# A change to a kernel

A Trainium2 kernel in Tile. Each change is traced through the code before it is run; then its result is given, and at the end why.

## The inputs

From the reference program:

~~~python
D_MODEL = 2048
BATCH = 1
SEQ = 256
DEPTH = 2
HEAD_DIM = 128
N_MIX_HEADS = D_MODEL // HEAD_DIM
N_MIXERS = 4
GROUP_HEADS = N_MIX_HEADS // N_MIXERS
GROUP_W = GROUP_HEADS * HEAD_DIM
MIX_W = N_MIXERS * GROUP_W
BLOCK_Q = 128
ROPE_THETA = 500000.0
FOX_HEADS = GROUP_HEADS
MLA_HEADS = GROUP_HEADS
MLA_Q_RANK = 384
MLA_KV_RANK = 256
MLA_NOPE = 128
MLA_ROPE = 64
MLA_V = 128
SGU_GROUPS = GROUP_HEADS
SGU_CH = HEAD_DIM
SGU_CHUNK = 128
DIFF_HEADS = GROUP_HEADS
DIFF_D = HEAD_DIM // 2
DIFF_ROT = DIFF_D // 4
MEM_LEN = 256
CROSS_HEADS = 4
CROSS_HEAD_DIM = 128
CROSS_W = CROSS_HEADS * CROSS_HEAD_DIM
FFN_HIDDEN = ((8 * D_MODEL // 3 + 255) // 256) * 256
EPS = 1e-6
IN_SIZES = (GROUP_W, GROUP_W, GROUP_W, FOX_HEADS,
            MLA_Q_RANK, MLA_KV_RANK, MLA_ROPE,
            2 * GROUP_W,
            GROUP_W, GROUP_W, GROUP_W)
N_IN = 3 * GROUP_W + FOX_HEADS + MLA_Q_RANK + MLA_KV_RANK + MLA_ROPE + 2 * GROUP_W + 3 * GROUP_W
F32 = jnp.float32
~~~

The reference program's inputs, by name, type and shape:

~~~text
x: float32 [1, 256, 2048]
mem: float32 [1, 256, 2048]
positions: int32 [1, 256]
g_mix: float32 [2, 2048]
w_in: float32 [2, 2048, 4804]
b_f: float32 [2, 4]
g_cq: float32 [2, 384]
g_ckv: float32 [2, 256]
w_uq: float32 [2, 384, 768]
w_ukv: float32 [2, 256, 1024]
sgu_ln_g: float32 [2, 512]
sgu_ln_b: float32 [2, 512]
w_s: float32 [2, 4, 128, 128]
b_s: float32 [2, 4, 128]
lam_q1: float32 [2, 64]
lam_k1: float32 [2, 64]
lam_q2: float32 [2, 64]
lam_k2: float32 [2, 64]
g_diff: float32 [2, 128]
w_o: float32 [2, 2048, 2048]
g_mem: float32 [2048]
g_cross: float32 [2, 2048]
w_cq: float32 [2, 2048, 512]
w_ck: float32 [2, 2048, 512]
w_cv: float32 [2, 2048, 512]
w_co: float32 [2, 512, 2048]
g_ffn: float32 [2, 2048]
w_gate: float32 [2, 2048, 5632]
w_up: float32 [2, 2048, 5632]
w_down: float32 [2, 5632, 2048]
g_final: float32 [2048]
~~~

## The kernel

This version passes the check below. Parts that the changes do not touch are left out, as marked.

~~~python
import math
from collections import deque
from contextlib import ExitStack
import numpy as np
import concourse.bass as bass
import concourse.tile as tile
from concourse import mybir
from concourse.masks import make_identity
F32 = mybir.dt.float32
F32R = mybir.dt.float32r
I32 = mybir.dt.int32
AF = mybir.ActivationFunctionType
ALU = mybir.AluOpType
AX = mybir.AxisListType
PSUM = bass.MemoryType.PSUM
P = 128
T = 2
S = T * P
D = 2048
L = 2
EPS = 1e-6
NC = 4
NEG = -3.0e38
FFN = 5632
NCH = FFN // 512
COLS = dict(
# ... lines 27 to 29 left out
SLOTS = 21
AHEAD = 3
LEAD = 8
O_ORDER = [4, 5, 6, 7, 12, 13, 14, 15, 0, 1, 2, 3, 8, 9, 10, 11]
RAWS = 4
POOLED = ("wco", "wo", "cq", "fk", "fv")
PI_LO = float(np.nextafter(np.float32(np.pi), np.float32(0)))
MAGIC = 1.5 * 2.0 ** 23
def _two_pi_parts():
    def cut(v, bits):
        m, e = math.frexp(v)
        return math.ldexp(math.floor(m * 2 ** bits), e - bits)
    c1 = cut(2 * math.pi, 12)
    c2 = cut(2 * math.pi - c1, 12)
    c3 = float(np.float32(2 * math.pi - c1 - c2))
    return c1, c2, c3
def _freqs():
    f = [500000.0 ** (-i / r) for r in (64, 16) for i in range(0, r, 2)]
    return np.broadcast_to(np.array(f, np.float64).astype(np.float32), (P, 40)).copy()
class Task:
    def __init__(self, gen, deps=()):
        self.gen, self.done, self.deps = gen, False, deps
    def step(self):
        if not self.done:
            try:
                next(self.gen)
            except StopIteration:
                self.done = True
    def drain(self):
        for t in self.deps:
            t.drain()
        while not self.done:
            self.step()
class Until:
    def __init__(self, task, cond):
        self.task, self.cond = task, cond
    def drain(self):
        while not self.cond():
            self.task.step()
class Split:
    def __init__(self, n):
        self.parts, self.tasks, self.lazy = [None] * n, [[] for _ in range(n)], None
        self.late = None
    def prepare(self, k):
        if self.lazy is not None:
            self.lazy[k].drain()
    def need(self, k):
        for t in self.tasks[k // 4]:
            t.drain()
        if self.late is not None and k >= 2:
            self.late.drain()
    def hi(self, k):
        return self.parts[k // 4][0][:, k % 4, :]
    def lo(self, k):
        return self.parts[k // 4][1][:, k % 4, :]
class Group:
    def __init__(self, name, blocks, ncols, xs, turned, done, ks=None, last=False, begin=None, hold=0):
        self.name, self.blocks, self.ncols, self.xs, self.turned, self.done = name, blocks, ncols, xs, turned, done
        self.ks = list(range(sum(k for _, k in blocks))) if ks is None else ks
        self.last, self.begin, self.hold = last, begin, hold
        self.ps = None
class Unit:
    def __init__(self, group, block, k0, n, i):
        self.group, self.block, self.k0, self.n, self.i = group, block, k0, n, i
class Block:
    def __init__(self, src, cols):
        self.src, self.cols, self.raw = src, cols, None
class Kernel:
    def __init__(self, ctx, tc, a, out):
        self.tc, self.nc, self.a, self.out = tc, tc.nc, a, out
        pool = lambda n, b, **k: ctx.enter_context(tc.tile_pool(name=n, bufs=b, **k))
        self.const = pool("const", 1)
        self.xpool = pool("xpool", 1)
        self.raw = pool("raw", RAWS)
        self.whl = pool("whl", 5)
        self.slots = pool("slots", SLOTS)
# ... lines 106 to 111 left out
    def slot(self, name, dtype=F32, shape=(P, 4, 256)):
        return self.slots.tile(list(shape), dtype, tag="slot", name=name)
    def split_tile(self, name):
        return (self.slot(name + "_hi", F32R), self.slot(name + "_lo", F32R))
    def bank(self, name):
        return self.psa.tile([P, 512], F32, tag="att", name=name)
    def tbank(self, name):
        return self.pst.tile([P, 512], F32, tag="tp", name=name)
    def sm(self, name, n, bufs=None):
        return self.small.tile([P, n], F32, tag=f"sm_{name}", name=name, bufs=bufs)
    def soon(self, gen, deps=()):
        t = Task(gen, deps)
        self.urgent.append(t)
        return t
    def later(self, gen):
        def f():
            yield
            yield from gen
        t = Task(f())
        self.background.append(t)
        return t
    @staticmethod
    def wait(*tasks):
        while not all(t.done for t in tasks):
            yield
    def step(self):
        for t in list(self.urgent):
            t.step()
        self.urgent = [t for t in self.urgent if not t.done]
        for t in list(self.background)[:2]:
            t.step()
        self.background = deque(t for t in self.background if not t.done)
    def high(self, src, hi, scale=None):
        if scale is None:
            self.nc.scalar.copy(hi, src)
        else:
            self.nc.scalar.activation(hi, src, AF.Identity, bias=0.0, scale=scale)
    def low(self, src, hi, lo, scale=None, eng=None):
        if scale is None:
            (eng or self.nc.vector).tensor_tensor(out=lo, in0=src, in1=hi.bitcast(F32), op=ALU.subtract)
        else:
            self.nc.vector.scalar_tensor_tensor(out=lo, in0=src, scalar=scale, in1=hi.bitcast(F32), op0=ALU.mult, op1=ALU.subtract)
    def split(self, src, hi, lo, scale=None, eng=None):
        self.high(src, hi, scale)
        self.low(src, hi, lo, scale, eng)
    def split_turned(self, tv, part, j0, gains):
        n = tv.shape[1]
        for i in range(n):
            self.high(tv[:, i, :], part[0][:, j0 + i, :], gains[:, i : i + 1])
        for i in range(n):
            self.low(tv[:, i, :], part[0][:, j0 + i, :], part[1][:, j0 + i, :], gains[:, i : i + 1])
    def drive(self, groups):
        units, held = [], []
        for g in groups:
            i, own = 0, []
            for src, kper in g.blocks:
                b = Block(src, kper * g.ncols)
                step = 1 if not units and not own else 1024 // g.ncols if g.ncols in (256, 512) else 2
                for k0 in range(0, kper, step):
                    n = min(step, kper - k0)
                    own.append(Unit(g, b, k0, n, i))
                    i += n
            if g.hold:
# ... lines 175 to 179 left out
        for i, u in enumerate(units):
            while ready < min(len(units), i + 1 + AHEAD):
                self.convert(units[ready])
                ready += 1
            if u.i == 0 and u.group.begin is not None:
                u.group.begin()
            if u.group.last and u.i >= len(u.group.ks) - LEAD:
                if u.i == len(u.group.ks) - LEAD:
                    for t in range(T):
                        for v in units[i:]:
                            self.multiply_natural(v, [t])
                        u.group.done(u.group.ps, t)
                continue
            if u.group.turned:
# ... lines 194 to 196 left out
            if u.i + u.n == len(u.group.ks):
                u.group.done(u.group.ps)
            self.step()
    def convert(self, u):
        nc, b, nw = self.nc, u.block, u.n * u.group.ncols
        at = self.blocks_.index(b)
        while self.fetched < min(len(self.blocks_), at + RAWS):
            f = self.blocks_[self.fetched]
            f.raw = self.raw.tile([P, 2048], F32, tag="raw", name="raw")
            if self.fetched in self.with_block:
                for i, c in enumerate(range(0, f.cols, nw // u.n)):
                    self.with_block[self.fetched](i)
                    nc.sync.dma_start(f.raw[:, c : c + nw // u.n], f.src[:, c : c + nw // u.n])
            else:
                nc.sync.dma_start(f.raw[:, : f.cols], f.src)
            self.fetched += 1
        for i in range(u.n):
            u.group.xs.prepare(u.group.ks[u.i + i])
        u.hi = self.whl.tile([P, 1024], F32R, tag="whi", name="whi")
        u.lo = self.whl.tile([P, 1024], F32R, tag="wlo", name="wlo")
        self.split(b.raw[:, u.k0 * u.group.ncols : u.k0 * u.group.ncols + nw], u.hi[:, :nw], u.lo[:, :nw], eng=nc.gpsimd if u.group.name in POOLED and u.i % 4 == 0 else None)
    def operands(self, u):
        g = u.group
        if g.ps is None:
            if g.last:
                g.ps = [self.bank(g.name) for _ in range(T)]
            else:
                w = self.psw.tile([P, 2, 512], F32, tag="w", name=g.name)
                g.ps = [w[:, i, :] for i in range(2)]
        for i in range(u.n):
            g.xs.need(g.ks[u.i + i])
            yield u.i + i, g.ks[u.i + i], u.hi[:, i * g.ncols : (i + 1) * g.ncols], u.lo[:, i * g.ncols : (i + 1) * g.ncols]
    def multiply_natural(self, u, ts):
        g, mm = u.group, self.nc.tensor.matmul
        for i, k, wh, wl in self.operands(u):
            for t in ts:
                o = g.ps[t][:, : g.ncols]
                xh, xl = g.xs.hi(k)[:, t * P : (t + 1) * P], g.xs.lo(k)[:, t * P : (t + 1) * P]
                mm(o, xh, wh, start=(i == 0), stop=False)
                mm(o, xh, wl, start=False, stop=False)
                mm(o, xl, wh, start=False, stop=(i == len(g.ks) - 1))
    def multiply_turned(self, u):
        g, mm = u.group, self.nc.tensor.matmul
        nj = g.ncols // P
        for i, k, wh, wl in self.operands(u):
            for j in range(nj):
                o = g.ps[j // 2][:, (j % 2) * S : (j % 2 + 1) * S]
                end = i == len(g.ks) - 1 and (j % 2 == 1 or j == nj - 1)
                h, l = wh[:, j * P : (j + 1) * P], wl[:, j * P : (j + 1) * P]
                mm(o, h, g.xs.hi(k), start=(i == 0 and j % 2 == 0), stop=False)
                mm(o, h, g.xs.lo(k), start=False, stop=False)
                mm(o, l, g.xs.hi(k), start=False, stop=end)
    def blocks(self, name, l, g=None, kper=4):
        ap = self.a[name][l] if g is None else self.a[name][l, g]
        return [(ap[b], kper) for b in range(ap.shape[0])]
    def power(self, dst, src, n):
        self.nc.gpsimd.tensor_tensor(out=dst, in0=src, in1=self.mhalf[:, :n], op=ALU.pow)
    def rms(self, sumsq, n, width, name):
        v = self.sm(name + "v", n)
        self.nc.vector.tensor_scalar(v[:], sumsq, 1.0 / width, EPS, ALU.mult, ALU.add)
        r = self.sm(name, n)
        self.power(r[:], v[:], n)
        return r
    def square_sum(self, src, acc):
        junk = self.work.tile([P, 512], F32, tag="junk", name="junk", bufs=1)
        self.nc.scalar.activation(junk[:, : src.shape[-1]], src, AF.Square, accum_out=acc)
    def new_norm(self, name):
        stats = self.const.tile([P, T * NC], F32, name=name + "st")
        return Split(NC), stats[:].rearrange("p (t c) -> p t c", t=T)
    def norm_chunk(self, st, c, g, name, early):
        nc, xs, stats, xc = self.nc, st[0], st[1], self.x[c]
        part = xs.parts[c] = self.split_tile(name)
        for t in range(T):
            self.square_sum(xc[:, t, :], stats[:, t, c : c + 1])
        st[4] += 1
        yield
        yield
        if early:
            raw = self.slot("xT")
            yield from self.turn_blocks(xc[:], raw)
        for b in range(2):
            tv = raw[:, 2 * b : 2 * b + 2, :] if early else self.turn(xc, 2 * b, 2, "xT")
            self.split_turned(tv, part, 2 * b, self.gains[:, g, 4 * c + 2 * b : 4 * c + 2 * b + 2])
            yield
    def finish_norm(self, stats, name, res):
        ss = self.sm(name + "ss", T)
        self.nc.vector.tensor_reduce(ss[:], stats[:], AX.X, ALU.add)
        res.append(self.rms(ss[:], T, D, name))
        yield
    def spread(self, r, name, rb):
        nc = self.nc
        dg = self.work.tile([P, S], F32, tag="diag", name="diag", bufs=1)
        for t in range(T):
            nc.vector.tensor_scalar(dg[:, t * P : (t + 1) * P], self.ident[:], r[:, t : t + 1], None, ALU.mult)
        yield
        ps = self.bank(name + "ps")
        nc.tensor.matmul(ps[:, :S], self.ones[:], dg[:], start=True, stop=True)
        nc.scalar.copy(rb[:], ps[:, :S])
    @staticmethod
    def twice(ap):
        return ap.unsqueeze(1).to_broadcast([P, 2, S])
# ... lines 298 to 310 left out
    def times(self, r, scale):
        if scale is None:
            return r
        rs = self.sm("rs", T)
        self.nc.vector.tensor_scalar(rs[:], r[:], scale, None, ALU.mult)
        return rs
    def out_natural(self, ps, lo, n, dst, r=None):
        nc = self.nc
        for t in range(T):
            o, i = dst[:, t, :], ps[t][:, lo : lo + n]
            if r is None:
                nc.scalar.copy(o, i)
            else:
                nc.scalar.mul(o, i, r[:, t : t + 1])
    def turn(self, nat, j0, n, name):
        tp = self.tbank(name)
        for j in range(n):
            for t in range(T):
                self.nc.tensor.transpose(tp[:, j * S + t * P : j * S + (t + 1) * P], nat[:, t, (j0 + j) * P : (j0 + j + 1) * P], self.ident[:])
        return tp[:].rearrange("p (j s) -> p j s", j=2)[:, :n, :]
    def turn_blocks(self, nat, dst, n=4):
        src = nat.rearrange("p t (c b i) -> p t c b i", c=4, b=4)
        for i in range(16):
            a, b = i % 4, i // 4
            o = dst[32 * b : 32 * b + 32].rearrange("p c (t a j) -> p t c a j", t=T, a=4)
            self.nc.vector.transpose(o[:, :, :, a, :], src[32 * a : 32 * a + 32, :, :, b, :])
            if i % n == n - 1:
                yield
    def scores(self, pairs, name="s"):
        ps = self.bank(name)
        first = True
        for q, off, nk in ((1, 0, S), (0, S, P)):
            for n, (x, y) in enumerate(pairs):
                if x.dtype == F32R:
                    nk = S
                self.nc.tensor.matmul(ps[:, off : off + nk], x[:, q * P : (q + 1) * P], y[:, :nk], start=first, stop=(q == 0 and n == len(pairs) - 1))
                first = False
        return ps
    def soft(self, ps, name):
        nc = self.nc
        p = self.work.tile([P, 512], F32, tag="p", name=name + "p", bufs=6)
# ... lines 352 to 362 left out
    def inverse(self, sums):
        inv = self.sm("inv", 2, bufs=4)
        self.nc.vector.reciprocal(inv[:], sums[:])
        return inv
    def normalise(self, p, inv):
        for i, (off, nk) in enumerate(((0, S), (S, P))):
            self.nc.vector.tensor_scalar(p[:, off : off + nk], p[:, off : off + nk], inv[:, i : i + 1], None, ALU.mult)
    def turn_p(self, p, name):
        nc = self.nc
        ps = self.tbank(name)
        nc.tensor.transpose(ps[:, 0:P], p[:, S : S + P], self.ident[:])
        nc.tensor.transpose(ps[:, P : 2 * P], p[:, 0:P], self.ident[:])
        nc.tensor.transpose(ps[:, 2 * P : 3 * P], p[:, P : 2 * P], self.ident[:])
        pt = self.work.tile([P, 384], F32, tag="pt", name=name + "t", bufs=3)
        nc.scalar.copy(pt[:], ps[:, :384])
        return pt
    def attend(self, h, pairs, v, y, name):
# ... lines 380 to 388 left out
        o = self.bank(name + "o")
        nc.tensor.matmul(o[:, 0:S], v[:, 0, h * P : (h + 1) * P], pt[:, 0:S], start=True, stop=False)
        nc.tensor.matmul(o[:, P:S], v[:, 1, h * P : (h + 1) * P], pt[:, S : S + P], start=False, stop=True)
        self.split(o[:, :S], y[0][:, h, :], y[1][:, h, :])
    def attend_diff(self, h, l, dq, dk, dv, on, ss):
        nc = self.nc
        maps = [self.bank("d%ds" % (i + 1)) for i in range(2)]
        for q, off, nk in ((1, 0, S), (0, S, P)):
            for i, ps in enumerate(maps):
                r = slice(64 * i, 64 * i + 64)
                nc.tensor.matmul(ps[:, off : off + nk], dq[r, h, q * P : (q + 1) * P], dk[r, h, :nk], start=(q == 1), stop=(q == 0))
        (p1, s1), (p2, s2) = [self.soft(ps, "d%d" % (i + 1)) for i, ps in enumerate(maps)]
        yield
        yield
        self.normalise(p1, self.inverse(s1))
        c2 = self.sm("c2", 2)
        nc.vector.tensor_scalar(c2[:], self.inverse(s2)[:], self.neglam[:, l : l + 1], None, ALU.mult)
        for i, (off, nk) in enumerate(((0, S), (S, P))):
            nc.vector.scalar_tensor_tensor(out=p1[:, off : off + nk], in0=p2[:, off : off + nk], scalar=c2[:, i : i + 1], in1=p1[:, off : off + nk], op0=ALU.mult, op1=ALU.add)
        yield
        yield
        yield
        pt = self.turn_p(p1, "dpt")
        yield
        yield
        o = self.bank("do")
        hs = slice(h * P, (h + 1) * P)
        nc.tensor.matmul(o[:, 0:P], pt[:, 0:P], dv[:, 0, hs], start=True, stop=False)
        nc.tensor.matmul(o[:, P:S], pt[:, P:S], dv[:, 0, hs], start=False, stop=False)
        nc.tensor.matmul(o[:, P:S], pt[:, S : S + P], dv[:, 1, hs], start=False, stop=True)
        nc.vector.tensor_copy(on[:, :, hs], o[:, :S].rearrange("p (t d) -> p t d", t=T))
        yield
        for t in range(T):
            self.square_sum(on[:, t, hs], ss[:, 4 * t + h : 4 * t + h + 1])
    def finish_diff(self, l, heads, on, ss, y):
        nc = self.nc
        for t in heads:
            t.drain()
        lam_init = 0.8 - 0.6 * math.exp(-0.3 * l)
        rd = self.rms(ss[:], 8, P, "drms")
        nc.gpsimd.tensor_scalar(rd[:], rd[:], 1.0 - lam_init, None, ALU.mult)
        for t in range(T):
            ov = on[:, t, :].rearrange("p (h d) -> p h d", h=4)
            nc.gpsimd.tensor_tensor(out=ov, in0=ov, in1=rd[:, 4 * t : 4 * t + 4].unsqueeze(2).to_broadcast([P, 4, P]), op=ALU.mult)
        yield
        yield
        raw = self.slot("ydT")
        yield from self.turn_blocks(on[:], raw)
        for b in range(2):
            self.split(raw[:, 2 * b : 2 * b + 2, :], y[0][:, 2 * b : 2 * b + 2, :], y[1][:, 2 * b : 2 * b + 2, :], self.gsm[:, l, 5:6])
            yield
    def rope(self, x, heads, width, half, cos, sin):
        eng = self.nc.gpsimd
        xv = x.rearrange("p t (h w) -> p t h w", h=heads)
        tmp = self.slot("rope", shape=(P, 4, T, heads, half))
        x1, x2 = xv[:, :, :, 0:half], xv[:, :, :, half : 2 * half]
        c = cos.unsqueeze(2).to_broadcast([P, T, heads, half])
        s = sin.unsqueeze(2).to_broadcast([P, T, heads, half])
        m = [tmp[:, i] for i in range(4)]
        eng.tensor_tensor(out=m[0], in0=x1, in1=c, op=ALU.mult)
        eng.tensor_tensor(out=m[1], in0=x2, in1=s, op=ALU.mult)
        eng.tensor_tensor(out=m[2], in0=x1, in1=s, op=ALU.mult)
        eng.tensor_tensor(out=m[3], in0=x2, in1=c, op=ALU.mult)
        eng.tensor_tensor(out=x1, in0=m[0], in1=m[1], op=ALU.subtract)
        eng.tensor_tensor(out=x2, in0=m[2], in1=m[3], op=ALU.add)
    def constants(self):
        nc, a, c = self.nc, self.a, self.const
        self.gains = c.tile([P, 7, 16], F32, name="gains")
        nc.scalar.dma_start(self.gains[:], a["gains"])
        self.warm = c.tile([P, 1], F32, name="warm")
        self.ones = c.tile([P, P], F32, name="ones")
        nc.vector.memset(self.ones[:], 1.0)
        self.ident = c.tile([P, P], F32, name="ident")
        make_identity(nc, self.ident[:])
        self.mhalf = c.tile([P, 8], F32, name="mhalf")
        nc.vector.memset(self.mhalf[:], -0.5)
        nc.scalar.copy(self.warm[:], self.ones[:, 0:1])
    def constants_mix(self):
        nc, a, c = self.nc, self.a, self.const
        self.gsm = c.tile([P, L, 6], F32, name="gsm")
        nc.gpsimd.dma_start(self.gsm[:], a["gsm"])
        self.bf = c.tile([P, L * 4], F32, name="bf")
        nc.gpsimd.dma_start(self.bf[:], a["bf"].partition_broadcast(P))
        posi = c.tile([P, T], I32, name="posi")
        nc.gpsimd.dma_start(posi[:], a["pos"])
        fr = c.tile([P, 40], F32, name="fr")
        nc.gpsimd.dma_start(fr[:], a["freqs"])
        lq = self.work.tile([1, L, 4, 64], F32, tag="lq", name="lq", bufs=1)
        nc.gpsimd.dma_start(lq[:].rearrange("p l i d -> p (l i d)"), a["lam"])
        self.mask = c.tile([P, S], F32, name="mask")
        nc.gpsimd.memset(self.mask[:], 0.0)
        nc.gpsimd.affine_select(out=self.mask[:, P:], in_=self.mask[:, P:], compare_op=ALU.is_ge, fill=NEG, base=0, pattern=[[-1, P]], channel_multiplier=1)
        self.upper = c.tile([P, 3 * P], F32, name="upper")
        nc.gpsimd.memset(self.upper[:, 0:P], 0.0)
        nc.gpsimd.memset(self.upper[:, P:], 1.0)
        nc.gpsimd.affine_select(out=self.upper[:, P : 2 * P], in_=self.upper[:, P : 2 * P], compare_op=ALU.is_ge, fill=0.0, base=0, pattern=[[1, P]], channel_multiplier=-1)
        for _ in range(8):
            yield
        self.pick = c.tile([P, 6], F32, name="pick")
        for i in range(4):
            nc.vector.tensor_reduce(self.pick[:, i : i + 1], self.ident[:].rearrange("p (h i) -> p h i", h=4)[:, :, i], AX.X, ALU.add)
        for i in range(2):
            nc.vector.tensor_tensor(out=self.pick[:, 4 + i : 5 + i], in0=self.pick[:, 2 * i : 2 * i + 1], in1=self.pick[:, 2 * i + 1 : 2 * i + 2], op=ALU.add)
        dots = c.tile([1, L, 2], F32, name="dots")
        lj = c.tile([1, 64], F32, name="lj")
        for l in range(L):
            for i in range(2):
                nc.vector.tensor_tensor_reduce(out=lj[:], in0=lq[:, l, 2 * i, :], in1=lq[:, l, 2 * i + 1, :], scale=1.0, scalar=0.0, op0=ALU.mult, op1=ALU.add, accum_out=dots[:, l, i : i + 1])
        ex = c.tile([1, L, 2], F32, name="ex")
        nc.scalar.activation(ex[:], dots[:], AF.Exp)
        yield
        nl = c.tile([1, L], F32, name="nl")
        for l in range(L):
            lam_init = 0.8 - 0.6 * math.exp(-0.3 * l)
            nc.vector.scalar_tensor_tensor(out=nl[:, l : l + 1], in0=ex[:, l, 1:2], scalar=lam_init, in1=ex[:, l, 0:1], op0=ALU.subtract, op1=ALU.subtract)
        yield
        yield
        ps = self.bank("lam")
        nc.tensor.matmul(ps[:, :L], self.ones[0:1, :], nl[:], start=True, stop=True)
        self.neglam = c.tile([P, L], F32, name="neglam")
        nc.scalar.copy(self.neglam[:], ps[:, :L])
        pos = c.tile([P, T], F32, name="pos")
        nc.vector.tensor_copy(pos[:], posi[:])
        ang = c.tile([P, T, 40], F32, name="ang")
        for t in range(T):
            nc.vector.tensor_scalar(ang[:, t, :], fr[:], pos[:, t : t + 1], None, ALU.mult)
        kk = c.tile([P, T, 40], F32, name="kk")
        c1, c2, c3 = _two_pi_parts()
        for f in (2.0 ** 20, 2.0 ** 10, 1.0):
            nc.vector.tensor_scalar(kk[:], ang[:], 1.0 / (2 * math.pi * f), MAGIC, ALU.mult, ALU.add)
            nc.vector.tensor_scalar(kk[:], kk[:], MAGIC, None, ALU.subtract)
            for cc in (c1, c2, c3):
                nc.vector.scalar_tensor_tensor(out=ang[:], in0=kk[:], scalar=-cc * f, in1=ang[:], op0=ALU.mult, op1=ALU.add)
            yield
        nc.vector.tensor_scalar(ang[:], ang[:], PI_LO, -PI_LO, ALU.min, ALU.max)
        self.sin = c.tile([P, T, 40], F32, name="sin")
        self.cos = c.tile([P, T, 40], F32, name="cos")
        nc.vector.scalar_tensor_tensor(out=kk[:], in0=ang[:], scalar=-1.0, in1=ang[:], op0=ALU.mult, op1=ALU.min)
# ... lines 527 to 531 left out
    def latent(self, nat, w, nk, off, l, name, xs):
        nc = self.nc
        ss = self.sm(name + "ss", T)
        for t in range(T):
            self.square_sum(nat[:, t, :], ss[:, t : t + 1])
        rc = self.rms(ss[:], T, w, name + "r")
        for _ in range(3):
# ... lines 539 to 549 left out
    def gates(self, z, rows):
        nc = self.nc
        for _ in range(3):
# ... lines 553 to 559 left out
        lf2 = self.work.tile([P, T, 4, 32], F32, tag="lf2", name="lf2", bufs=1)
# ... lines 561 to 573 left out
        for t in range(T):
            nc.tensor.matmul(cp[:, :S], lf2[:, t].rearrange("p h i -> p (h i)"), self.upper[:, P - t * P : 3 * P - t * P], start=(t == 0), stop=(t == 1))
        part = self.slot("cum", F32R, shape=(P, 2, S))
        self.split(cp[:, :S], part[:, 0, :], part[:, 1, :])
# ... lines 578 to 584 left out
    def diff_operand(self, nat, dst, n):
        self.rope(nat, 8, 64, 8, self.cos[:, :, 32:40], self.sin[:, :, 32:40])
        yield
        yield
        yield from self.turn_blocks(nat, dst, n)
    def mla_rotary(self, qr, qrT, kr, krT):
        nc = self.nc
# ... lines 592 to 603 left out
    def gate_weights(self, l, wsT, bs, lnw):
        nc, a = self.nc, self.a
        nc.gpsimd.dma_start(wsT[:], a["w_sT"][l])
        nc.gpsimd.dma_start(bs[:], a["b_s"][l])
        nc.gpsimd.dma_start(lnw[:].rearrange("p i d -> p (i d)"), a["ln"][l].partition_broadcast(P))
        yield
        yield
        nc.gpsimd.affine_select(out=wsT[:], in_=wsT[:], compare_op=ALU.is_ge, fill=0.0, base=0, pattern=[[0, 4], [1, P]], channel_multiplier=-1)
    def gate_norm(self, v, lnw):
        nc = self.nc
        for t in range(T):
# ... lines 615 to 619 left out
            nc.vector.tensor_scalar(ve[:], mv[:, 1:2], EPS, None, ALU.add)
            rs = self.sm("lnr", 1)
            self.power(rs[:], ve[:], 1)
            yield
            nc.vector.tensor_scalar(v[:, t, :], v[:, t, :], mv[:, 0:1], rs[:], ALU.subtract, ALU.mult)
            nc.gpsimd.tensor_tensor(out=v[:, t, :], in0=v[:, t, :], in1=lnw[:, 0, :], op=ALU.mult)
            nc.gpsimd.tensor_tensor(out=v[:, t, :], in0=v[:, t, :], in1=lnw[:, 1, :], op=ALU.add)
            yield
    def gate_mix(self, u, v, wsT, bs, y):
        nc = self.nc
        for t in range(T):
            mx = self.bank("mx")
            for g in range(4):
                hs = slice(g * P, (g + 1) * P)
                nc.tensor.matmul(mx[:, hs], wsT[:, g, :], v[:, t, hs], start=(g == 0), stop=(g == 3))
            for g in range(4):
                hs = slice(g * P, (g + 1) * P)
                nc.vector.scalar_tensor_tensor(out=u[:, t, hs], in0=mx[:, hs], scalar=bs[:, g : g + 1], in1=u[:, t, hs], op0=ALU.add, op1=ALU.mult)
        yield
        raw = self.slot("ysT")
        yield from self.turn_blocks(u[:], raw)
        for b in range(2):
            self.split(raw[:, 2 * b : 2 * b + 2, :], y[0][:, 2 * b : 2 * b + 2, :], y[1][:, 2 * b : 2 * b + 2, :])
            yield
    def mixers(self, l, norm, st, mem):
        y = Split(4)
        s = {}
        hT, rr = norm[0], norm[2]
        cqT, ckvT = Split(1), Split(1)
        def out_dq(ps):
            yield from self.wait(norm[3], self.ready)
            done_turned("dq", 64.0 ** -0.5, self.diff_operand)(ps)
        def done_dq(ps):
            s["dq0"] = self.soon(out_dq(ps), [norm[3], self.ready])
        def done_m1(ps):
            s["dq0"].drain()
            r = rr[0]
            z = self.sm("fz", 8, bufs=1)
            for t in range(T):
                self.nc.vector.scalar_tensor_tensor(out=z[:, 4 * t : 4 * t + 4], in0=ps[t][:, 0:4], scalar=r[:, t : t + 1], in1=self.bf[:, 4 * l : 4 * l + 4], op0=ALU.mult, op1=ALU.add)
            nat = self.slot("cq", shape=(P, T, 384))
            self.out_natural(ps, 4, 384, nat, r)
            cqT.parts[0] = self.split_tile("cqT")
            cqT.tasks[0] = [self.soon(self.latent(nat, 384, 3, 0, l, "cq", cqT))]
            s["rows"] = self.slot("rows", F32R, shape=(P, 2, S))
            s["gates"] = self.soon(self.gates(z, s["rows"]))
        def done_m2(ps):
            r = rr[0]
            krs = self.slot("kr", shape=(P, 2, 2, S))
            s["kr"], s["krT"] = krs[:, 0, :, :P], krs[:, 1, 0, :]
            self.out_natural(ps, 256, 64, s["kr"][:, :, 0:64], r)
            nat = self.slot("ckv", shape=(P, T, 256))
            self.out_natural(ps, 0, 256, nat, r)
            ckvT.parts[0] = self.split_tile("ckvT")
            ckvT.tasks[0] = [self.soon(self.latent(nat, 256, 2, 3, l, "ckv", ckvT))]
        def done_turned(name, scale, turn):
            def f(ps):
                nat = self.slot(name, shape=(P, T, 512))
                self.out_natural(ps, 0, 512, nat, self.times(rr[0], scale))
                s[name] = self.slot(name + "T")
                s["t" + name] = self.soon(turn(nat[:], s[name], 2))
            return f
        def done_latent(name, scale=None):
            def f(ps):
                s[name] = self.slot(name)
                t = s["t" + name] = self.soon(self.out_turned(ps, s[name], None, scale))
                t.drain()
            return f
        def done_uqr(ps):
            s["qr"] = self.slot("qr", shape=(P, T, 256))
            for t in range(T):
                self.nc.scalar.mul(s["qr"][:, t, :], ps[t][:, :256], 192.0 ** -0.5)
            s["qrT"] = self.slot("qrT", shape=(P, 2, S))
            s["rot"] = self.soon(self.mla_rotary(s["qr"], s["qrT"], s["kr"], s["krT"]))
        def done_uv(ps):
            s["lv"] = self.slot("lv", shape=(P, T, 512))
            self.out_natural(ps, 0, 512, s["lv"])
            y.parts[1] = self.split_tile("ym")
            def head(h):
                yield from self.wait(s["rot"], s["tuqn"], s["tukn"])
                yield
                b = (h % 2) * 64
                pairs = [(s["uqn"][:, h, :], s["ukn"][:, h, :]), (s["qrT"][b : b + 64, h // 2, :], s["krT"][b : b + 64, :])]
                yield from self.attend(h, pairs, s["lv"], y.parts[1], "m")
            y.tasks[1] = [self.later(head(h)) for h in range(4)]
        def done_dv(ps):
            dv = self.slot("dv", shape=(P, T, 512))
            self.out_natural(ps, 0, 512, dv, rr[0])
            def all_heads():
                on = self.slot("on", shape=(P, T, 512))
                ss = self.sm("dss", 8, bufs=1)
                yield from self.wait(s["tdq"], s["tdk"])
                heads = [Task(self.attend_diff(h, l, s["dq"], s["dk"], dv, on, ss)) for h in range(4)]
                i = 0
                while not heads[-1].done:
                    for t in heads[: i // 3 + 1]:
                        t.step()
                    i += 1
                    yield
                y.parts[3] = self.split_tile("yd")
                yield from self.finish_diff(l, heads, on, ss, y.parts[3])
            y.tasks[3] = [self.later(all_heads())]
        def done_fv(ps):
            fv = self.slot("fv", shape=(P, T, 512))
            self.out_natural(ps, 0, 512, fv, rr[0])
            y.parts[0] = self.split_tile("yf")
            def head(h):
                yield from self.wait(s["gates"], s["tfq"], s["tfk"])
                yield
                rows = s["rows"][32 * h : 32 * h + 4]
                yield from self.attend(h, [(rows[:, 1, :], rows[:, 0, :]), (s["fq"][:, h, :], s["fk"][:, h, :])], fv, y.parts[0], "f")
            y.tasks[0] = [self.later(head(h)) for h in range(4)]
        def done_v(ps):
            v = s["v"] = self.slot("v", shape=(P, T, 512))
            s["ws"] = self.slot("wsT", shape=(P, 4, P))
            s["bs"] = self.sm("bs", 4, bufs=1)
            lnw = self.slot("lnw", shape=(P, 2, 512))
            s["gw"] = self.soon(self.gate_weights(l, s["ws"], s["bs"], lnw))
            for t in range(T):
                self.nc.scalar.activation(v[:, t, :], ps[t], AF.Gelu_apprx_tanh, bias=0.0, scale=rr[0][:, t : t + 1])
            s["gn"] = self.soon(self.gate_norm(v, lnw))
        def done_u(ps):
            u = self.slot("u", shape=(P, T, 512))
            y.parts[2] = self.split_tile("ys")
            for t in range(T):
                self.nc.scalar.activation(u[:, t, :], ps[t], AF.Gelu_apprx_tanh, bias=0.0, scale=rr[0][:, t : t + 1])
            def mix():
                s["gw"].drain()
                s["gn"].drain()
                yield from self.gate_mix(u, s["v"], s["ws"], s["bs"], y.parts[2])
            y.tasks[2] = [self.soon(mix())]
        def group(name, turned, done):
            return Group(name, self.blocks("w_" + name, l), COLS[name][1] - COLS[name][0], hT, turned, done)
        def up(name, xs, kper, ncols, turned, done):
            return Group(name, self.blocks("w_" + name, l, kper=kper), ncols, xs, turned, done)
        yield group("dq", False, done_dq)
        yield group("m1", False, done_m1)
# ... lines 757 to 767 left out
        yield group("u", False, done_u)
        for c in range(NC):
            yield Group("wo", self.blocks("w_o", l, c), 512, y, False, self.into_x(c, st, 1 + 3 * l, "cT", c < NC - 1), O_ORDER, begin=mem if c == NC - 1 else None, hold=0 if c else 4)
    def into_x(self, c, st=None, g=None, name=None, early=False):
        def f(ps):
            for t in range(T):
                x = self.x[c][:, t, :]
                self.nc.vector.tensor_tensor(out=x, in0=ps[t][:], in1=x, op=ALU.add)
            if st is not None:
                st[0].tasks[c] = [self.soon(self.norm_chunk(st, c, g, name, early))]
                if c == NC - 1:
                    self.norm_after(st)
        return f
    def norm_after(self, st):
        chunks = [t for c in st[0].tasks for t in c]
        def f():
            while st[4] < NC:
                yield
            yield
            yield from self.finish_norm(st[1], "rn", st[2])
        st[3] = self.soon(f(), chunks)
    def norm(self, name):
        xs, stats = self.new_norm(name)
        return [xs, stats, [], None, 0]
    def take(self, m, xs, k, g):
        part, j = xs.parts[k // 4], k % 4
        self.split(m[:, j, :], part[0][:, j, :], part[1][:, j, :], self.gains[:, g, k : k + 1])
    def squares(self, m, c, acc):
        nc = self.nc
        nc.scalar.square(m[:], m[:])
        yield
        add = lambda o, a, b: nc.gpsimd.tensor_tensor(out=o, in0=a, in1=b, op=ALU.add)
        add(m[:, 0:2, :], m[:, 0:2, :], m[:, 2:4, :])
        add(acc[:] if c == 0 else m[:, 0, :], m[:, 0, :], m[:, 1, :])
        if c:
            add(acc[:], acc[:], m[:, 0, :])
    def from_squares(self, acc, res, r):
        ps = self.bank("ss")
        for t in range(T):
            self.nc.tensor.matmul(ps[:, t : t + 1], acc[:, t * P : (t + 1) * P], self.ones[:, 0:1], start=(t == 0), stop=(t == T - 1))
        v = self.sm("ssv", T)
        self.nc.vector.tensor_scalar(v[:], ps[:, 0:T], 1.0 / D, EPS, ALU.mult, ALU.add)
        self.power(r[:], v[:], T)
        res.append(r)
        yield
    def memory(self, xs, acc):
        def fetch(c):
            m = self.slot("memT")
            self.nc.gpsimd.dma_start(m[:].rearrange("p j s -> p (j s)"), self.a["memT"][c])
            return m
        xs.taken = 0
        m = fetch(0)
        yield
        for c in range(NC):
            nxt = fetch(c + 1) if c + 1 < NC else None
            xs.parts[c] = self.split_tile("memTs")
            for j in range(4):
# ... lines 825 to 827 left out
            xs.taken += 1
            if acc is not None:
                yield from self.squares(m, c, acc)
            m = nxt
            yield
    def memory_rms(self, acc, taken, res):
        while not taken.done:
            yield
        yield
        yield from self.from_squares(acc, res, self.const.tile([P, T], F32, name="memr"))
        rb = self.const.tile([P, S], F32, name="memrb")
        yield from self.spread(res[0], "memr", rb)
        res.append(rb)
    def start_memory(self, l, memT, mres):
        def f():
            acc = self.const.tile([P, S], F32, name="macc") if l == 0 else None
            t = self.soon(self.memory(memT, acc))
            for c in range(NC):
                memT.tasks[c] = [Until(t, lambda c=c: memT.taken > c)]
            if l == 0:
                memT.rms = self.soon(self.memory_rms(acc, t, mres), [t])
        return f
    def attend_memory(self, before, q, kT, h, p_out):
        nc = self.nc
        yield from self.wait(*before)
        if h < 2:
            yield
        ps = self.bank("cs")
        for t in range(T):
            nc.tensor.matmul(ps[:, t * S : (t + 1) * S], q[:, h, t * P : (t + 1) * P], kT[:, h, :], start=(t == 0), stop=(t == 1))
        nm = self.sm("nm", 2, bufs=4)
        nc.vector.tensor_reduce(nm[:], ps[:].rearrange("p (t k) -> p t k", t=T), AX.X, ALU.max, negate=True)
        p = self.work.tile([P, 512], F32, tag="p", name="cp", bufs=6)
# ... lines 861 to 867 left out
        yield
        tp = self.tbank("cpt")
        for kt in range(2):
            for t in range(T):
                nc.tensor.transpose(tp[:, kt * S + t * P : kt * S + (t + 1) * P], p[:, t * S + kt * P : t * S + (kt + 1) * P], self.ident[:])
        nc.scalar.copy(p_out, tp[:])
    def cross(self, l, norm, st, memT, mres):
        s = {}
        y, cT = Split(1), norm[0]
        def out_q(ps):
            nat = self.slot("cq", shape=(P, T, 512))
            self.out_natural(ps, 0, 512, nat, self.times(norm[2][0], 128.0 ** -0.5))
            s["q"] = self.slot("cqT")
            yield
            yield from self.turn_blocks(nat[:], s["q"])
        def done_q(ps):
            norm[3].drain()
            s["tq"] = self.soon(out_q(ps))
        def done_k(ps):
            if l == 0:
                memT.rms.drain()
            kT = self.slot("ckT")
            s["tk"] = self.soon(self.out_turned(ps, kT, mres[1]))
            s["p"] = [self.slot("cpT", shape=(P, 2, 512)) for _ in range(2)]
            s["heads"] = [self.later(self.attend_memory((s["tq"], s["tk"]), s["q"], kT, h, s["p"][h // 2][:, h % 2, :])) for h in range(4)]
        def out_v(ps, hh):
# ... lines 894 to 902 left out
            for i in range(2):
                h = 2 * hh + i
                for kt in range(2):
                    self.nc.tensor.matmul(o[:, i * S : (i + 1) * S], v[:, kt, h * P : (h + 1) * P], s["p"][hh][:, i, kt * S : (kt + 1) * S], start=(i == 0 and kt == 0), stop=(i == 1 and kt == 1))
            ov = o[:].rearrange("p (i s) -> p i s", i=2)
            self.split(ov, y.parts[0][0][:, 2 * hh : 2 * hh + 2, :], y.parts[0][1][:, 2 * hh : 2 * hh + 2, :])
        def done_v(hh):
            def f(ps):
                s["tv%d" % hh] = self.soon(out_v(ps, hh))
                if hh == 1:
                    y.tasks[0] = [s["tv0"]]
                    y.late = s["tv1"]
            return f
        yield Group("cq", self.blocks("w_cq", l), 512, cT, False, done_q)
        yield Group("ck", self.blocks("w_ck", l), 512, memT, True, done_k)
        for hh in range(2):
            yield Group("cv", self.blocks("w_cv", l, hh, 8), 256, memT, False, done_v(hh))
        for c in range(NC):
            yield Group("wco", self.blocks("w_co", l, c), 512, y, False, self.into_x(c, st, 2 + 3 * l, "fT"), hold=0 if c else 1)
    def ffn(self, l, norm, st):
        nc, a, fT = self.nc, self.a, norm[0]
        s = {}
        def done_gate(ps):
            norm[3].drain()
            r = norm[2][0]
            s["g"] = self.slot("silu", shape=(P, T, 512))
            for t in range(T):
                nc.scalar.activation(s["g"][:, t, :], ps[t], AF.Silu, bias=0.0, scale=r[:, t : t + 1])
        def out_up(ps, g, part):
            r = norm[2][0]
            for t in range(T):
                nc.vector.scalar_tensor_tensor(out=g[:, t, :], in0=ps[t], scalar=r[:, t : t + 1], in1=g[:, t, :], op0=ALU.mult, op1=ALU.mult)
            yield
            raw = self.slot("hidT")
            yield from self.turn_blocks(g, raw)
            for b in range(2):
                self.split(raw[:, 2 * b : 2 * b + 2, :], part[0][:, 2 * b : 2 * b + 2, :], part[1][:, 2 * b : 2 * b + 2, :])
                yield
        def done_up(hid, j):
            def f(ps):
                hid.parts[j] = self.split_tile("hid")
                hid.tasks[j] = [self.soon(out_up(ps, s["g"], hid.parts[j]))]
            return f
        for j0, j1 in ((0, 6), (6, NCH)):
            hid = Split(j1 - j0)
            for j in range(j0, j1):
                yield Group("gate", self.blocks("w_gate", l, j), 512, fT, False, done_gate)
                yield Group("up", self.blocks("w_up", l, j), 512, fT, False, done_up(hid, j - j0))
            for c in range(NC):
                w = [(a["w_down"][l, c, b], 4) for b in range(j0, j1)]
                if j1 < NCH:
                    done = self.into_x(c)
                elif l + 1 < L:
                    done = self.into_x(c, st, 3 * (l + 1), "hT", c < NC - 1)
                else:
                    done = self.final(c, st[1])
                yield Group("down", w, 512, hid, False, done, last=(l == L - 1 and j1 == NCH and c == NC - 1))
    def final(self, c, stats):
        nc = self.nc
        def add(ps, t):
            x = self.x[c][:, t, :]
            nc.vector.tensor_tensor(out=x, in0=ps[t][:], in1=x, op=ALU.add)
            self.square_sum(x, stats[:, t, c : c + 1])
            return x, self.gf[c // 2][:, (c % 2) * 512 : (c % 2 + 1) * 512]
        def whole(ps):
            if c == 0:
                self.gf = [self.slot("gf", shape=(P, 1024)) for _ in range(2)]
                for i in range(2):
                    nc.gpsimd.dma_start(self.gf[i][:], self.a["g_final"][:, i * 1024 : (i + 1) * 1024].partition_broadcast(P))
            for t in range(T):
                x, g = add(ps, t)
                nc.gpsimd.tensor_tensor(out=x, in0=x, in1=g, op=ALU.mult)
        def finish(ps, t):
            xc, g = add(ps, t)
            ss = self.sm("rfinss", 1)
            nc.vector.tensor_reduce(ss[:], stats[:, t, :], AX.X, ALU.add)
            r = self.rms(ss[:], 1, D, "rfin")
            for i in (0, 1, 2, 3):
                x = self.x[i][:, t, :]
                if i == 1 or (i == 0 and t == 0):
                    nc.scalar.mul(x, x, r[:])
                elif i == 2 and t == 0:
                    nc.gpsimd.tensor_scalar(x, x, r[:], None, ALU.mult)
                elif i == 3:
                    nc.vector.scalar_tensor_tensor(out=x, in0=x, scalar=r[:], in1=g, op0=ALU.mult, op1=ALU.mult)
                else:
                    nc.vector.tensor_scalar(x, x, r[:], None, ALU.mult)
                nc.sync.dma_start(self.out[t * P : (t + 1) * P, i * 512 : (i + 1) * 512], x)
        return finish if c == NC - 1 else whole
    def run(self):
        nc, a = self.nc, self.a
        self.constants()
        self.x = [self.xpool.tile([P, T, 512], F32, name=f"x{c}") for c in range(NC)]
        norm = self.norm("n0")
        hT, res = norm[0], norm[2]
        acc = self.const.tile([P, S], F32, name="xacc")
        xT = [self.slot("xT") for _ in range(NC)]
        def fetch(c):
            def f(i):
                nc.sync.dma_start(xT[c][:, i, :], a["xT"][c, :, i * S : (i + 1) * S])
            return f
        def first(k):
            if k % 4 == 0:
                hT.parts[k // 4] = self.split_tile("hT")
            self.take(xT[k // 4], hT, k, 0)
            yield
        def setup():
            for c in range(NC):
                while not hT.lazy[4 * c + 3].done:
                    yield
                yield from self.squares(xT[c], c, acc)
                nc.sync.dma_start(self.x[c][:], a["x"][:, c * 512 : (c + 1) * 512].rearrange("(t p) d -> p t d", p=P))
            yield
            yield
            yield
            yield from self.from_squares(acc, res, self.const.tile([P, T], F32, name="xr"))
        self.with_block = {c: fetch(c) for c in range(NC)}
        hT.lazy = [Task(first(k)) for k in range(4 * NC)]
        norm[3] = self.soon(setup(), hT.lazy)
        self.ready = self.soon(self.constants_mix())
        groups, mres = [], []
        for l in range(L):
            after = self.norm("n1")
            memT = Split(NC)
            groups += self.mixers(l, norm, after, self.start_memory(l, memT, mres))
            norm, after = after, self.norm("n2")
            groups += self.cross(l, norm, after, memT, mres)
            norm, after = after, self.norm("n0")
            groups += self.ffn(l, norm, after)
            norm = after
        self.drive(groups)
def _pack(w, kper=4):
    lead, (k, n) = w.shape[:-2], w.shape[-2:]
    w = w.reshape(lead + (k // (P * kper), kper, P, n))
    w = np.swapaxes(w, -3, -2)
    return np.ascontiguousarray(w.reshape(lead + (k // (P * kper), P, kper * n)))
def _groups(w, width=512):
    l, k, n = w.shape
    return w.reshape(l, k, n // width, width).transpose(0, 2, 1, 3)
def _ktiles(w, order):
    l, g, k, n = w.shape
    return w.reshape(l, g, k // P, P, n)[:, :, order].reshape(l, g, k, n)
def _layout(i):
    f = {k: np.asarray(v) for k, v in i.items()}
    a = {}
    for name, (lo, hi) in COLS.items():
        a["w_" + name] = _pack(f["w_in"][:, :, lo:hi])
    uq = f["w_uq"].reshape(L, 384, 4, 192)
    a["w_uqn"] = _pack(uq[..., :128].reshape(L, 384, 512), 3)
    a["w_uqr"] = _pack(uq[..., 128:].reshape(L, 384, 256), 3)
    uk = f["w_ukv"].reshape(L, 256, 4, 256)
    a["w_ukn"] = _pack(uk[..., :128].reshape(L, 256, 512), 2)
    a["w_uv"] = _pack(uk[..., 128:].reshape(L, 256, 512), 2)
    a["w_o"] = _pack(_ktiles(_groups(f["w_o"]), O_ORDER))
    a["w_cq"] = _pack(f["w_cq"])
    a["w_ck"] = _pack(f["w_ck"])
    a["w_cv"] = _pack(_groups(f["w_cv"], 256), 8)
    a["w_co"] = _pack(_groups(f["w_co"]))
    a["w_gate"] = _pack(_groups(f["w_gate"]))
    a["w_up"] = _pack(_groups(f["w_up"]))
    a["w_down"] = _pack(_groups(f["w_down"]))
    a["x"] = f["x"].reshape(S, D)
    for name, key in (("xT", "x"), ("memT", "mem")):
        a[name] = f[key].reshape(S, NC, 4, P).transpose(1, 3, 2, 0).reshape(NC, P, 4 * S)
    a["pos"] = np.ascontiguousarray(f["positions"].reshape(T, P).T)
    a["freqs"] = _freqs()
    g = np.stack([f["g_mix"][0], f["g_cross"][0], f["g_ffn"][0], f["g_mix"][1], f["g_cross"][1], f["g_ffn"][1], f["g_mem"]])
    a["gains"] = np.ascontiguousarray(g.reshape(7, 16, P).transpose(2, 0, 1))
    gs = np.concatenate([f["g_cq"].reshape(L, 3, P), f["g_ckv"].reshape(L, 2, P), f["g_diff"].reshape(L, 1, P)], 1)
    a["gsm"] = np.ascontiguousarray(gs.transpose(2, 0, 1))
    a["bf"] = f["b_f"].reshape(1, L * 4)
    a["lam"] = np.ascontiguousarray(np.stack([f["lam_q1"], f["lam_k1"], f["lam_q2"], f["lam_k2"]], 1).reshape(1, L * 256))
    a["w_sT"] = np.ascontiguousarray(f["w_s"].transpose(0, 3, 1, 2))
    a["b_s"] = np.ascontiguousarray(f["b_s"].transpose(0, 2, 1))
    a["ln"] = np.ascontiguousarray(np.stack([f["sgu_ln_g"], f["sgu_ln_b"]], 1).reshape(L, 1, 1024))
    a["g_final"] = f["g_final"].reshape(1, D)
    return {k: np.ascontiguousarray(v) for k, v in a.items()}
def _build(arrays):
    import concourse.bacc as bacc
    nc = bacc.Bacc("TRN2", target_bir_lowering=False, num_devices=1)
    aps = {n: nc.dram_tensor(f"in_{n}", v.shape, mybir.dt.from_np(v.dtype), kind="ExternalInput").ap() for n, v in arrays.items()}
    out = nc.dram_tensor("out_0", (S, D), F32, kind="ExternalOutput").ap()
    with tile.TileContext(nc) as tc:
        with ExitStack() as ctx:
            ctx.enter_context(tc.manual_schedule())
            Kernel(ctx, tc, aps, out).run()
    return nc
def kernel(**inputs):
    from concourse.bass_utils import run_bass_kernel_spmd
    arrays = _layout(inputs)
    nc = _build(arrays)
    r = run_bass_kernel_spmd(nc, [{f"in_{n}": v for n, v in arrays.items()}], core_ids=[0])
    return r.results[0]["out_0"].reshape(1, S, D)
~~~

## The check

Each version is built for the chip and then run in the instruction-level simulator with its race detector on. The run must end, and the outputs must be finite and agree with the reference within bounds. A version can fail by a data race, a semaphore race, a deadlock, NaN or inf, wrong values, a read of memory that it has not written, or a refusal by the build. The simulator fills memory that was never written with NaN and refuses most reads of bytes that still belong to an earlier tile. Tile gives a tile its slot at its first write; tiles of one tag take their slots in the order in which the code first writes them, while other ready work may be reordered; a deadlock over slots is found when the kernel is built. The race detector takes semaphore waits and drains, with what follows from them, as order. Queue order serves between TensorE's matmuls and transposes, except in the row-tile case below; on another engine it does not order a compute instruction's write after an earlier compute instruction's read, whatever the distance. It also counts as data races, when nothing orders them, two engines on one PSUM bank and 32-partition quadrant, reads included; two matmuls from different row tiles of one tiling mode into one bank and quadrant; and two Pool instructions in which different Q7 cores both read or both write the same 16 partitions, the cores being counted from each operand's start partition. A wait on an engine's compute instruction covers its earlier compute instructions. Most reads of SBUF or PSUM bytes last written under another tensor's name are refused, padding included.

## Change 1, to the kernel above

~~~diff
--- before.py
+++ after.py
@@ -451,8 +451,9 @@
         eng.tensor_tensor(out=m[3], in0=x2, in1=c, op=ALU.mult)
         eng.tensor_tensor(out=x1, in0=m[0], in1=m[1], op=ALU.subtract)
         eng.tensor_tensor(out=x2, in0=m[2], in1=m[3], op=ALU.add)
-    def constants(self):
+    def constants(self, first):
         nc, a, c = self.nc, self.a, self.const
+        nc.scalar.dma_start(first, a["xT"][0, :, 0:S])
         self.gains = c.tile([P, 7, 16], F32, name="gains")
         nc.scalar.dma_start(self.gains[:], a["gains"])
         self.warm = c.tile([P, 1], F32, name="warm")
@@ -463,6 +464,9 @@
         self.mhalf = c.tile([P, 8], F32, name="mhalf")
         nc.vector.memset(self.mhalf[:], -0.5)
         nc.scalar.copy(self.warm[:], self.ones[:, 0:1])
+        idle = self.tbank("idle")
+        for i in range(7):
+            nc.tensor.matmul(idle[:, :P], self.ones[:], self.ones[:], start=(i == 0), stop=(i == 6))
     def constants_mix(self):
         nc, a, c = self.nc, self.a, self.const
         self.gsm = c.tile([P, L, 6], F32, name="gsm")
@@ -991,15 +995,15 @@
         return finish if c == NC - 1 else whole
     def run(self):
         nc, a = self.nc, self.a
-        self.constants()
+        xT = [self.slot("xT") for _ in range(NC)]
+        self.constants(xT[0][:, 0, :])
         self.x = [self.xpool.tile([P, T, 512], F32, name=f"x{c}") for c in range(NC)]
         norm = self.norm("n0")
         hT, res = norm[0], norm[2]
-        acc = self.const.tile([P, S], F32, name="xacc")
-        xT = [self.slot("xT") for _ in range(NC)]
         def fetch(c):
             def f(i):
-                nc.sync.dma_start(xT[c][:, i, :], a["xT"][c, :, i * S : (i + 1) * S])
+                if c or i:
+                    nc.sync.dma_start(xT[c][:, i, :], a["xT"][c, :, i * S : (i + 1) * S])
             return f
         def first(k):
             if k % 4 == 0:
@@ -1007,15 +1011,21 @@
             self.take(xT[k // 4], hT, k, 0)
             yield
         def setup():
+            while not hT.lazy[-1].done:
+                yield
             for c in range(NC):
-                while not hT.lazy[4 * c + 3].done:
-                    yield
-                yield from self.squares(xT[c], c, acc)
                 nc.sync.dma_start(self.x[c][:], a["x"][:, c * 512 : (c + 1) * 512].rearrange("(t p) d -> p t d", p=P))
-            yield
-            yield
-            yield
-            yield from self.from_squares(acc, res, self.const.tile([P, T], F32, name="xr"))
+            for _ in range(3):
+                yield
+            for c in range(NC):
+                for t in range(T):
+                    self.square_sum(self.x[c][:, t, :], norm[1][:, t, c : c + 1])
+                yield
+            rs = []
+            yield from self.finish_norm(norm[1], "rn", rs)
+            r = self.const.tile([P, T], F32, name="xr")
+            nc.vector.tensor_copy(r[:], rs[0][:])
+            res.append(r)
         self.with_block = {c: fetch(c) for c in range(NC)}
         hT.lazy = [Task(first(k)) for k in range(4 * NC)]
         norm[3] = self.soon(setup(), hT.lazy)
~~~

### Trace

1. The diff, hunk by hunk.
- Hunk 1: `constants` gains `first` and issues a ScalarE-queue DMA of `a["xT"][0, :, 0:S]` into `xT[0][:, 0, :]` (tag "slot", [128, 256] fp32).
- Hunk 2: seven matmuls `ones.T @ ones` into `idle[:, :P]`, a tile of pool `pst`, tag "tp".
- Hunk 3a: the four `xT` slot tiles are made before `constants`; `xacc` is removed; `fetch` skips c = 0, i = 0.
- Hunk 3b: `setup` waits for `hT.lazy[-1]`, loads `self.x[0..3]`, fills `norm[1]` by `square_sum`, calls `finish_norm`, and copies the result into const tile `xr`. `squares` and `from_squares` are no longer called there.

2. The moved load. `a["xT"]` has shape (4, 128, 1024), so `[0, :, 0:S]` is [128, 256], the same piece that `f(0)` of `fetch(0)` loaded. Source and destination are both fp32, so it is a plain copy without a cast. Is any piece of `xT` left unwritten? In `convert`, the fetch loop runs `while self.fetched < min(len, at + RAWS)`. At the first unit at = 0, so blocks 0 to 3 are fetched. That unit has `step = 1`, so `nw // u.n` = ncols. `COLS` is left out; `out_natural(ps, 0, 512, ...)` in `done_turned` implies 512, and f.cols = 4 × 512 = 2048 gives i = 0..3.
- c = 0, i = 0: skipped, written in `constants`.
- c = 0, i = 1: columns 256:512 loaded.
- c = 2, i = 0: `c or i` is true, loaded.
- c = 3, i = 3: columns 768:1024 loaded.
All 16 pieces have exactly one writer under the name of their tile.

3. Order for that piece. The reader is `take(xT[0], hT, 0, 0)`, traced in `prepare` after `constants` has run, so Tile places a wait on the DMA's completion. The other three writes to `xT[0]` come from the SP queue and cover disjoint columns, so no two DMAs touch the same bytes. First-write order in tag "slot" is still `xT[0]`, `xT[1]`, `xT[2]`, `xT[3]`, then `hT_hi`, since `constants` writes no other slot tile.

4. The idle matmuls. `self.ones` is [128, 128] fp32 in SBUF, written by `nc.vector.memset(self.ones[:], 1.0)` before them; the first matmul waits on VectorE, and TensorE queue order covers the other six. Output is 128 fp32 columns, within one bank. Trip 0 has `start=True`, which by the Trainium skill, "PSUM — Partial Sum Buffer", clears the written-bits of the bank on all four quadrants and overwrites, giving 128.0. Trip 3 accumulates to 512.0, and trip 6 with `stop=True` gives 896.0: finite. All seven use the full 128 rows, so no second row tile is involved.

5. The bank after `idle`. Nobody reads `idle`. Can it hold a "tp" slot for ever, or collide with the next tenant? Its only accessors are the seven matmuls, which depend on one memset, so its release is reached whatever the `bufs` of `pst` (left out). The printed users of `tbank` (`turn`, `turn_p`, `attend_memory`) first write by `nc.tensor.transpose`, behind the release, and their readers read only columns the transposes wrote: `tp[...][:, :n, :]`, `ps[:, :384]`, `tp[:]`. The stale 896.0 values are overwritten before any read there.

6. When `setup` proceeds. `drive` converts `AHEAD` = 3 units ahead and `convert` calls `prepare` for each k, so `hT.lazy[15]` is drained while group dq is still running; the earlier lazies were drained in k order. `Task.drain` also drains `deps` = `hT.lazy` first, so a forced drain cannot spin. One step then issues the four x loads, three yields follow, and the square sums take one step per chunk. The removed waits were those of `squares` on `xT` and of `from_squares` on `acc` and bank "ss". Each `xT[c]` is now released after its four `take` calls, which is earlier than before, so slot pressure falls.

7. The statistics. `norm[1]` is the view `p (t c) -> p t c` of const tile "n0st", [128, 8].
- c = 0: columns 0 and 4.
- c = 2: columns 2 and 6.
- c = 3: columns 3 and 7.
All eight are written before `tensor_reduce(ss[:], stats[:], AX.X, ALU.add)`, which crosses from ScalarE to VectorE with a Tile wait. `self.x[c][:, t, :]` is [128, 512], matching `junk[:, :512]`. The `junk` tile has `bufs=1`; each call makes a new tile that follows the release of the last, so the eight writes are chained. Layout: `(t p) d -> p t d` puts token t·128 + p at partition p, and `ss[p, t]` sums four chunks of 512, that is D = 2048. `rms` then gives (ss/2048 + EPS)^-0.5, the quantity `from_squares` gave with `1.0 / D`.

8. Does the name "n0st" clash? `self.norm("n0")` is also called at the end of each layer's setup, so three tiles share the tag in a pool with one buffer. The first was never written before this change; now it is written and read in `setup`. The second is first written in `norm_chunk` after layer 0's down projection, or never accessed before that, long after the reduce in step 7, which releases the first. The third is first written in `final`. Writes follow code order and each tile's eight columns are written under its own tile before its reduce, so no cycle and no foreign read arises.

9. The small tags "sm_rnss", "sm_rnv", "sm_rn". `finish_norm` appends to `rs` before its `yield`, so `rs[0]` exists when the generator resumes. `power` writes it on GpSimd and `nc.vector.tensor_copy(r[:], rs[0][:])` reads it with a cross-engine wait; shapes are [128, 2] on both sides. After the copy the "sm_rn" slot is free, so the next `finish_norm` in `norm_after` is not blocked by the mixers, which hold `xr` instead. Later norms see each ring shifted by one slot, with the same number of live tiles.

10. Readers of `rr[0]`. `out_dq` runs `self.wait(norm[3], self.ready)` before `done_turned`, and `done_m1` starts with `s["dq0"].drain()`, whose deps include `norm[3]`. `res.append(r)` is the last line of `setup`, so `rr[0]` is `xr`, already written. The dq result stays in its `psw` tile until then. `operands` for the following group allocates its own "w" tile, and `done_m1` forces the readers of the dq tile to be traced before the third group starts. `setup` needs about nine steps after `lazy[15]`; m1 has several units, and the drain covers any remainder. The `bufs` of `psw` and parts of `drive` are left out.

11. Later writers of x. `into_x` adds into `self.x[c]` on VectorE after ScalarE's square sums read it; that write after read crosses engines and is tracked per tile. The loads precede both in trace order. Space shrinks by `xacc`'s 1 KiB per partition.

12. Weighing. No fault is certain and none was followed to a failure. The riskiest new accesses are the square sums into the shared "n0st" tag, closed by the reduce in `finish_norm` that releases the tile before layer 0's FFN, and the early write to `xT[0][:, 0, :]`, closed by `if c or i` leaving it a single writer. The residual risk lies in the unread `idle` tile and in left-out pool sizes. The version is expected to pass.

Verdict before the run: it passes the check (chance of passing: 85 in 100).

### Result

The version deadlocked.

~~~text
DeadlockException: Deadlock detected!
Tile raw_8626 (needed by I-8627, InstDMACopy from kernel.py::211) is waiting for a slot of tag 'raw' (without tag= or offset=, a tile's tag is its name) of pool 'raw' (bufs=4); all of that tag's slots are held by raw_8473, raw_8513, raw_8549, raw_8583.
Tile n0st_120 (needed by I-8606, InstActivation from kernel.py::262) is waiting for a slot of tag 'n0st' (without tag= or offset=, a tile's tag is its name) of pool 'const' (bufs=1); all of that tag's slots are held by n0st_123.
If the tiles on a line above must be live at the same time, raise bufs= for their tag or give some of them another tag.
  line 1103, in kernel: nc = _build(arrays)
  line 1095, in _build: with tile.TileContext(nc) as tc:
~~~

## Trying a fix

The n0st line is the root; the raw line, four held buffers and I-8627, is likely its consequence. `setup` is a generator that runs only in `drive`, but its `norm[1]` looks up `run`'s local `norm`, which the layer loop has by then rebound to layer 1's last `self.norm("n0")`. The loop makes the tiles n1st, n2st, n0st twice in succession, hence n0st_120 for layer 0 and n0st_123 for layer 1. The new `square_sum` line in `setup` first writes n0st_123, which `final` still has to use. Layer 0's `norm_chunk` (I-8606, line 262) then needs n0st_120 from the single slot. A repair has to bind the initial statistics before the loop and use them in both lines of `setup`; another buffer would only hide the wrong tile.

~~~diff
--- before.py
+++ after.py
@@ -1000,5 +1000,5 @@
         self.x = [self.xpool.tile([P, T, 512], F32, name=f"x{c}") for c in range(NC)]
         norm = self.norm("n0")
-        hT, res = norm[0], norm[2]
+        hT, stats, res = norm[0], norm[1], norm[2]
         def fetch(c):
             def f(i):
@@ -1020,8 +1020,8 @@
             for c in range(NC):
                 for t in range(T):
-                    self.square_sum(self.x[c][:, t, :], norm[1][:, t, c : c + 1])
+                    self.square_sum(self.x[c][:, t, :], stats[:, t, c : c + 1])
                 yield
             rs = []
-            yield from self.finish_norm(norm[1], "rn", rs)
+            yield from self.finish_norm(stats, "rn", rs)
             r = self.const.tile([P, T], F32, name="xr")
             nc.vector.tensor_copy(r[:], rs[0][:])
~~~

`stats` is never rebound in `run`, so `setup` writes and reduces the initial n0st tile. Its release follows the reduce, then layer 0's tile and layer 1's tile take the one slot in turn. No tile, instruction or byte of space is added. `res` and `hT` were already bound early. What remains is a second fault hidden by the deadlock, in the unread `idle` bank or in left-out buffer counts; neither shows a cycle in the printed code. Chance of passing: 90 in 100.

The patched version passed the check.

The pass confirms the early binding and leaves no second fault for the check; the patched version was not run on a chip. The patch cures the fault for the check and gives up no part of the change and no overlap. No other printed line of `setup` reads `norm`. That the `raw` line was only a consequence fits the pass. A second buffer was not run. By the printed code it would also end the wait, and `final` rewrites every column before it reduces it, so the values would still be right: the early binding is the clean repair, not the only one, and "has to" above is too strong.

## Why change 1 failed

The body of a generator looks up an enclosing local when it runs, not where it is written. A tile takes its slot at its first write, and in the message's pool 'const' with `bufs=1` the next tile of the tag must wait for its last access. In the passing kernel `setup` never named `norm`, so the last tile of the tag was first written in `final`, after layer 0's tile was released.

On a chip. The build stops while the instructions are being ordered, so no program exists and nothing reaches a chip.

The trace in hindsight. Step 8 found the shared tag and closed it wrongly: "The first was never written before this change; now it is written and read in `setup`" and "The third is first written in `final`." It took `norm[1]` to mean the list bound at `norm = self.norm("n0")`, without checking when the generator reads the name. So its claim that the reduce of step 7 "releases the first", and its conclusion that "no cycle" arises, are false too. The lines that decide this are printed: `self.drive(groups)` comes after `norm, after = after, self.norm("n0")` and `norm = after`.

Step 7 has the right columns and sums but never asks which of the three tiles they land in. Step 12's claim about the reduce "that releases the tile before layer 0's FFN" is false, since `final` still accesses the tile that `setup` reduces. Its next sentence looks in the wrong place too: the failure came from neither the `idle` tile nor a left-out pool size. Step 10 holds on the binding of `rr[0]`: `res` and `hT` are bound before the loop, and `mixers` takes `norm` as a parameter.

To carry over. When a change adds a use of an enclosing variable inside a deferred generator or callback, check what the name is bound to when the body runs, not where it is written. Then list first write and last access of each tile on a one-slot tag with that binding.
